# A change to a kernel

A Trainium2 kernel in Tile. Each change is traced through the code before it is run; then its result is given, and at the end why.

## The inputs

From the reference program:

~~~python
D_MODEL = 1024
BATCH = 1
SEQ = 256
DEPTH = 2
MIX_WIDTH = D_MODEL
MLA_HEADS = 8
MLA_V = (MIX_WIDTH // 2) // MLA_HEADS
MLA_NOPE = 64
MLA_ROPE = 32
MLA_Q_LORA = D_MODEL // 4
MLA_KV_LORA = D_MODEL // 8
FOX_HEADS = 8
FOX_HEAD_DIM = (MIX_WIDTH // 2) // FOX_HEADS
FOX_W = FOX_HEADS * FOX_HEAD_DIM
IN_SPLITS = (MLA_Q_LORA, MLA_KV_LORA, MLA_ROPE, FOX_W, FOX_W, FOX_W, FOX_HEADS)
IN_COLS = sum(IN_SPLITS)
Q_BLOCK = 128
ROPE_THETA = 10000.0
D_FF = D_MODEL * 7 // 2
N_EXPERTS = 8
TOP_K = 2
EPS = 1e-6
DEPTH_2 = 1
HEAD_DIM = 64
RWKV_HEADS = 8
RWKV_DIM = RWKV_HEADS * HEAD_DIM
LORA_W = 64
LORA_A = 64
LORA_G = 128
RWKV_COLS = 3 * RWKV_DIM + LORA_W + LORA_A + LORA_G
ATTN_PATTERNS = ((128, 1), (512, 4), (2048, 16))
ATTN_HEADS_PER_GROUP = 4
ATTN_HEADS = ATTN_HEADS_PER_GROUP * len(ATTN_PATTERNS)
ATTN_DIM = ATTN_HEADS * HEAD_DIM
ATTN_COLS = 3 * ATTN_DIM
ATTN_OUT_DIM = ATTN_HEADS_PER_GROUP * HEAD_DIM
ROT_DIM = HEAD_DIM // 4
ROPE_THETA_2 = 500000.0
def setup_inputs(seed=0):
    out = dict(first_inputs(seed))
    for name, value in second_inputs(seed + 1).items():
        if name != "x":
            out[name + "_2"] = value
    return out
def setup_inputs(seed=0):
    import zlib
    import numpy as np
    out = dict(_drawn_inputs(seed))
    spreads = {}
    factors = {'q_norm_g': 3.171,
     'norm1_g_2': 2.999,
     'a_gate0_2': 2.722,
     'gn_w_2': 25.458,
     'gn_b_2': 22.396,
     'q_norm_g_2': 6.99,
     'k_norm_g_2': 8.0,
     'b_merge_2': 6.474,
     'b_router_group_2': 33.715,
     'b_router_expert_2': 38.968,
     'norm2_g_2': 7.449}
    for name, (base, spread) in spreads.items():
        noise = np.random.default_rng([zlib.crc32(name.encode()), seed]).standard_normal(out[name].shape)
        drawn = base * np.exp(spread * noise) if base else spread * noise
        out[name] = jnp.asarray(drawn.astype(out[name].dtype))
    for name, factor in factors.items():
        out[name] = (out[name] * factor).astype(out[name].dtype)
    return out
~~~

## The kernel

This version passes the check below. Parts that the changes do not touch are left out, as marked.

~~~python
import itertools
import math
from contextlib import ExitStack, nullcontext
import numpy as np
import concourse.bass as bass
import concourse.tile as tile
from concourse import mybir
FT = mybir.dt.float32
FR = mybir.dt.float32r
I32 = mybir.dt.int32
AF = mybir.ActivationFunctionType
OP = mybir.AluOpType
AX = mybir.AxisListType
PSUM = bass.MemoryType.PSUM
P = 128
D = 1024
T = 256
NC = D // P
# ... lines 19 to 34 left out
def _consts():
    cols, at, n = [], {}, 0
    def put(name, a):
# ... lines 38 to 41 left out
        at[name] = (n, a.shape[1])
        n += a.shape[1]
        cols.append(a)
# ... lines 45 to 50 left out
def _consts1():
    cols, at, n = [], {}, 0
    def put(name, a):
        nonlocal n
        a = np.asarray(a, np.float32)
        at[name] = (n, a.shape[1])
        n += a.shape[1]
        cols.append(a)
# ... lines 59 to 70 left out
def _consts2():
    cols, at, n = [], {}, 0
    def put(name, a):
        nonlocal n
        a = np.asarray(a, np.float32)
        at[name] = (n, a.shape[1])
        n += a.shape[1]
        cols.append(a)
# ... lines 79 to 84 left out
def _consts4():
    cols, at, n = [], {}, 0
    def put(name, a):
        nonlocal n
        a = np.asarray(a, np.float32)
        at[name] = (n, a.shape[1])
        n += a.shape[1]
        cols.append(a)
# ... lines 93 to 108 left out
    for d in range(2):
        ms = []
        for m in (1, 2, 4, 8, 16):
            same = s32 // (2 * m) == t32 // (2 * m)
            lo, hi = (s32, t32) if d == 0 else (t32, s32)
            ms.append(same & ((lo // m) % 2 == 0) & ((hi // m) % 2 == 1))
# ... lines 115 to 118 left out
def _consts3():
    cols, at, n = [], {}, 0
    def put(name, a):
        nonlocal n
        a = np.asarray(a, np.float32)
        at[name] = (n, a.shape[1])
        n += a.shape[1]
        cols.append(a)
# ... lines 127 to 142 left out
class Ring:
# ... lines 144 to 147 left out
    def add(self, pool, slots, until=None, last=False, width=4096):
        self.sources.insert(len(self.sources) if last else 0, [pool, slots, 0, until, width])
    def plan(self, view, parts):
        self.queue.append((view, parts))
    def pump(self, limit=None):
        while self.issued < len(self.queue) and self.issued != limit:
# ... lines 154 to 162 left out
            self.live.append(view(t))
            self.held.append(src)
# ... lines 165 to 168 left out
    def free(self, n=1, at=0):
        for _ in range(n):
            self.held.pop(at)[2] -= 1
        self.pump()
class Kern:
    def __init__(self, tc, I, out, ctx):
        self.tc, self.nc, self.I, self.out, self.ctx = tc, tc.nc, I, out, ctx
        nc = self.nc
        self.const = ctx.enter_context(tc.tile_pool(name="const", bufs=1))
        self.ringp = ctx.enter_context(tc.tile_pool(name="ring", bufs=NRING))
        self.ring = Ring(nc, nc.sync)
        self.ring.add(self.ringp, NRING, width=4160)
# ... lines 181 to 200 left out
    def vector_rows(self, pool, eng, names, tag="vr"):
        rows = pool.tile([P, P], FT, name="vr", tag=tag, bufs=1)
        r, at = 0, []
        for name in names:
# ... lines 205 to 207 left out
            at.append((name, r, k, a.shape[0] if len(a.shape) > 1 else 1))
            r += k
        return rows, r, at
    def vector_cols(self, psum, rows, r, at, tag="vps"):
# ... lines 212 to 229 left out
    def start(self):
# ... lines 231 to 241 left out
        with tc.tile_pool(name="xld", bufs=2) as xp, tc.tile_pool(name="xps", bufs=2, space=PSUM) as pp:
# ... lines 243 to 255 left out
            self.load_positions(nc.sync, I["positions"], scratch)
            self.rope2 = self.c2.tile([P, 2, T], FT, tag="rope2", name="rope2")
            scratch2 = xp.tile([P, 3, T], FT, tag="rs", name="rs", bufs=2)
            self.load_positions(nc.sync, I["positions_2"], scratch2)
            self.fb = self.b1d.tile([P, 2, 8], FT, name="fb")
            nc.sync.dma_start(out=self.fb, in_=bass.AP(
                tensor=I["fox_forget_b"].tensor, offset=I["fox_forget_b"].offset, ap=[[0, P], [1, 16]]))
            self.ring.pump()
            self.vector_cols(pp, *first)
            self.ada_prep()
            for t in range(NT):
                for c0 in range(0, NC, 4):
                    ps = pp.tile([P, 4, P], FT, name="xps", tag="xps")
                    for c in range(4):
                        nc.tensor.transpose(ps[:, c], xs[t][:, (c0 + c) * P:(c0 + c + 1) * P], self.ident)
                    nc.vector.tensor_copy(self.xT[:, c0:c0 + 4, t * P:(t + 1) * P], ps)
            self.vector_cols(pp, *second)
            self.rope_table(scratch, self.c("invf1"), self.c("sgn1"), self.rope1)
            self.rope_table(scratch2, self.c("invf2"), self.c("sgn2"), self.rope2)
            self.preload(AF.Sqrt, self.rope2[:, 1])
    def stat(self, pool, ps, src, first, last, scale=1.0, tag="sq", bufs=2):
        sq = pool.tile([P, T], FT, tag=tag, name="sq", bufs=bufs)[:, :src.shape[-1]]
        self.nc.scalar.activation(sq, src, AF.Square, scale=scale)
        self.nc.tensor.matmul(ps, self.c("ones"), sq, start=first, stop=last)
    def stat_end(self, r, ps, n, eps):
        self.nc.scalar.activation(r, ps, AF.Sqrt, bias=eps, scale=1.0 / n)
        self.nc.vector.reciprocal(r, r)
    def token_stat(self, pool, sums, c, scale=1.0, tag="sq", bufs=2):
        acc, ps = sums
        sq = pool.tile([P, T], FT, tag=tag, name="sq", bufs=bufs) if c else acc
        self.nc.scalar.activation(sq, self.xT[:, c], AF.Square, scale=scale)
        one = self.c("ones")[:, 0:1]
        if c == NC - 1:
            self.token_sums(ps, acc, one, True, False)
            self.token_sums(ps, sq, one, False, True)
        elif c:
            self.nc.vector.tensor_add(acc, acc, sq)
    def token_sums(self, ps, x, w, first, last):
        for t in range(NT):
            self.nc.tensor.matmul(ps[:, t], x[:, t * P:(t + 1) * P], w, start=first and t == 0, stop=last,
                                  skip_group_check=True)
    def token_rstd(self, r, ps, n, eps):
        self.nc.scalar.activation(r, ps, AF.Sqrt, bias=eps, scale=1.0 / n)
        self.nc.vector.reciprocal(r, r)
    def spread(self, pool, ps, r, tag="ht", bufs=2):
        d = pool.tile([P, T], FT, tag=tag, name="diag", bufs=bufs)
        for t in range(NT):
            dt = d[:, t * P:(t + 1) * P]
            if t:
                self.nc.scalar.activation(dt, self.ident, AF.Copy, scale=r[:, t:t + 1])
            else:
                self.nc.vector.tensor_scalar(dt, self.ident, r[:, t:t + 1], None, op0=OP.mult)
            self.nc.tensor.matmul(ps[:, t * P:(t + 1) * P], self.c("ones"), dt, start=True, stop=True)
        return ps
    def rstd(self, pool, psum, groups, eps):
        G, vec = len(groups), self.nc.vector
        ps = psum.tile([P, G, NT, 1], FT, tag="n", name="rps", bufs=1)
        r = pool.tile([P, G, NT], FT, tag="rstd", name="rstd", bufs=2)
        for i, chunks in enumerate(groups):
            for j, ch in enumerate(chunks):
                sq = pool.tile([P, T], FT, tag="sq", name="sq", bufs=2)
                self.nc.scalar.activation(sq, ch, AF.Square)
                self.token_sums(ps[:, i], sq, self.c("ones")[:, 0:1], i == j == 0, j == len(chunks) - 1)
            self.nc.scalar.activation(r[:, i], ps[:, i, :, 0], AF.Sqrt, bias=eps, scale=1.0 / (P * len(chunks)))
        vec.reciprocal(r, r)
        ps = psum.tile([P, G, T], FT, tag="n", name="rps", bufs=1)
        return [self.spread(pool, ps[:, i], r[:, i]) for i in range(G)]
    def preload(self, func, after=None):
        if after is None:
            self.nc.scalar.activation(self.dummy, self.epst, func)
        else:
            self.nc.scalar.activation(self.dummy, after[:, 0:1], func, bias=self.epst, scale=0.0)
    def rms_mod(self, h, c, g1, shift, r):
        self.nc.vector.scalar_tensor_tensor(h[:, c], self.xT[:, c], g1[:, c:c + 1], r, op0=OP.mult, op1=OP.mult)
        self.nc.scalar.activation(h[:, c], h[:, c], AF.Identity, bias=shift[:, c:c + 1])
    def rms_mod_parts(self, *args):
        for hs in self.rms_mod_iter(*args):
            pass
        return hs
    def rms_mod_iter(self, pool, tmp, psum, g1, shift):
# ... lines 336 to 347 stand in the diff
    def split(self, hi, lo, src):
        self.nc.scalar.activation(hi, src, AF.Copy)
        self.nc.vector.tensor_tensor(lo, src, hi.bitcast(FT), op=OP.subtract)
    def split_w(self, pool, W, n0, m, bufs=4):
        K = W.shape[1]
        parts = [t[:, :K * m].rearrange("p (k m) -> p k m", k=K) for t in self.pair(pool, [P, 1024], "ws", bufs)]
        self.split(*parts, W[:, :, n0:n0 + m])
        return parts
    def product(self, ps, a, b, start, stop, **kw):
        pe = self.nc.tensor
        pe.matmul(ps, a[0], b[0], start=start, stop=False, **kw)
        pe.matmul(ps, a[0], b[1], start=False, stop=False, **kw)
        pe.matmul(ps, a[1], b[0], start=False, stop=stop, **kw)
    def shared(self, ps, i, a, b, start, stop):
        self.product(ps, a, b, start and i == 0, stop, skip_group_check=True)
    def gemm3(self, ps, w, h):
        K = w[0].shape[1]
        for k in range(K):
            self.product(ps, [x[:, k] for x in w], [x[:, k] for x in h], k == 0, k == K - 1)
    def gemm_t(self, ps, W, n0, m, h, ks=None):
        K = W.shape[1]
        for k in range(K):
            self.nc.tensor.matmul(ps, W[:, k, n0:n0 + m], h[:, k], start=(k == 0), stop=(k == K - 1))
    def ada_prep(self):
        nc = self.nc
        self.cpad = self.b1d.tile([P, NC, 32], FT, name="cpad")
        nc.vector.memset(self.cpad, 0.0)
        nc.scalar.activation(self.cpad[:, :, 0], self.vec["c"][0], AF.Silu)
        self.mod = [self.b1c.tile([P, 48], FT, name=f"mod{l}") for l in range(2)]
        self.g1 = [self.b1c.tile([P, 2, NC], FT, name=f"g1_{l}") for l in range(2)]
    def ada_step(self, *args):
        for _ in self.ada_iter(*args):
            pass
    def ada_iter(self, l, j, pool, psum, tag="g", at=0):
        nc = self.nc
# ... lines 383 to 388 stand in the diff
        self.ring.free(at=at)
        row = pool.tile([P, P], FT, tag="arow", name="arow")
        nc.scalar.activation(row, ps[:, :P], AF.Copy)
        yield
        ps2 = psum.tile([P, 512], FT, tag=tag, name="aps2")
        nc.tensor.transpose(ps2[:, :P], row, self.ident)
        self.ada_end(l, j, ps2[:, 0:P:32])
    def ada_sums(self, l, j, W, acc, k0, k1):
        vec = self.nc.vector
        for k in range(k0, k1):
            c = self.cpad[:, k, 0:1]
            if k:
                vec.scalar_tensor_tensor(acc, W[:, k], c, acc, op0=OP.mult, op1=OP.add)
            else:
                vec.tensor_scalar(acc, W[:, k], c, None, op0=OP.mult)
    def ada_sums_end(self, l, j, acc, pool, psum):
        nc = self.nc
        ps = psum.tile([P, 2, P], FT, tag="a", name="aps", bufs=1)
        for g in range(4):
            nc.tensor.matmul(ps[32 * g:32 * g + 32, 0], self.c("ones")[:, :32], acc[:, g * P:(g + 1) * P],
                             start=True, stop=True)
        row = pool.tile([P, P], FT, tag="arow", name="arow")
        nc.scalar.activation(row, ps[:, 0], AF.Copy)
        nc.tensor.transpose(ps[:, 1], row, self.ident)
        self.ada_end(l, j, ps[:, 1, 0:P:32])
    def ada_end(self, l, j, ps):
        nc = self.nc
        nc.vector.tensor_add(self.mod[l][:, 4 * j:4 * j + 4], ps, self.vec["ada_b"][l][:, 4 * j:4 * j + 4])
        for which, (sc, name) in enumerate(((1, "attn_norm_g"), (4, "ffn_norm_g"))):
            if j == 2 * sc + 1:
                nc.vector.scalar_tensor_tensor(self.g1[l][:, which], self.mod[l][:, 8 * sc:8 * sc + 8], 1.0,
                                               self.vec[name][l], op0=OP.add, op1=OP.mult)
    def load_positions(self, eng, positions, s):
        eng.dma_start(out=s[:, 0].bitcast(I32), in_=bass.AP(
            tensor=positions.tensor, offset=positions.offset, ap=[[0, P], [1, T]]))
    def rope_table(self, s, invf, sgn, out):
        nc = self.nc
        pi, ang, k = s[:, 0].bitcast(I32), s[:, 1], s[:, 2]
        nc.vector.tensor_copy(k, pi)
        nc.vector.tensor_scalar(ang, k, invf, None, op0=OP.mult)
        nc.vector.tensor_scalar(k, ang, 1.0 / TWO_PI, None, op0=OP.mult)
        nc.vector.tensor_scalar(k, k, ROUND, None, op0=OP.add)
        nc.vector.tensor_scalar(k, k, -ROUND, None, op0=OP.add)
        nc.vector.scalar_tensor_tensor(ang, k, -PI_A, ang, op0=OP.mult, op1=OP.add)
        nc.vector.scalar_tensor_tensor(ang, k, -PI_B, ang, op0=OP.mult, op1=OP.add)
        nc.vector.tensor_scalar(ang, ang, 3.1415925, -3.1415925, op0=OP.min, op1=OP.max)
        nc.scalar.activation(out[:, 1], ang, AF.Sin)
        nc.scalar.activation(k, ang, AF.Sin, scale=0.5)
        nc.vector.tensor_mul(k, k, k)
        nc.vector.tensor_scalar(out[:, 0], k, -2.0, 1.0, op0=OP.mult, op1=OP.add)
        nc.vector.tensor_scalar(out[:, 1], out[:, 1], sgn, None, op0=OP.mult)
def _spread(n, what):
    m = len(what)
    return {i: what[i * m // n] for i in range(n) if i * m // n != (i + 1) * m // n}
class Block1(Kern):
    ADA0 = 2, 3, 0, 1
    def plan_mixer(self, l, fill, second=lambda: None):
        I = self.I
        w = I["w_in"][l]
        f = lambda t: t[:, :3584].rearrange("p (c n) -> p c n", c=NC)
        self.ring.plan(f, [(lambda t: f(t)[:, :, 0:416], w[:, 0:416].rearrange("(c p) n -> p c n", p=P))])
        second()
        self.ring.plan(
            lambda t: (t[:, :1536].rearrange("p (c n) -> p c n", c=2), t[:, 1536:2560]),
            [(lambda t: t[:, :1536].rearrange("p (c n) -> p c n", c=2),
              I["w_uq"][l].rearrange("(c p) n -> p c n", p=P)),
             (lambda t: t[:, 1536:2560], I["w_ukv"][l])])
        fill(1)
        self.colblocks(w, 416, 928)
        fill(2)
        self.colblocks(w, 928, 1440)
        fill(2)
        self.colblocks(w, 1440, 1960, 520)
        fill(2)
    def out_norm(self, pool, psum, src, g):
        nc = self.nc
        r, = self.rstd(pool, psum, [[src[:, j] for j in range(4)]], self.epst)
        dst = self.pair(pool, [P, 4, T], "on")
        for j in range(4):
            o = pool.tile([P, T], FT, tag="ht", name="on", bufs=2)
            nc.vector.scalar_tensor_tensor(o, src[:, j], g[:, j:j + 1], r, op0=OP.mult, op1=OP.mult)
            self.split(dst[0][:, j], dst[1][:, j], o)
        return dst
    def mixer(self, l, WA, pool, keep, psum, fill):
        nc, ring = self.nc, self.ring
        act, vec, pool_e, pe = nc.scalar, nc.vector, nc.gpsimd, nc.tensor
        mod = self.mod[l]
        def mm(shape, name, tag="sc", bufs=2):
            return psum.tile(shape, FT, tag=tag, name=name, bufs=bufs)
        def g(shape, name):
            return psum.tile(shape, FT, tag="g", name=name)
        if l == 0:
            ps = psum.tile([P, NT, 1], FT, tag="n", name="rps", bufs=1)
            acc = keep.tile([P, T], FT, tag="sqs", name="sqs")
            for c in range(NC):
                self.token_stat(keep, (acc, ps), c)
            self.token_rstd(self.rt[:, 0], ps[:, :, 0], D, self.epst)
        pa, pb = g([P, 2, T], "pa"), g([P, 2, T], "pb")
        w = []
        def pieces(n):
            for _ in range(n):
                k = 2 * len(w)
                if k < 6:
                    w.append(self.split_w(self.wsp, WA[:, k:k + 2], 0, 448, 3))
                else:
                    w.append([pool.tile([P, 2, 512], FR, tag=t, name="ws")[:, :, :448] for t in ("vm", "vf")])
                    self.split(*w[-1], WA[:, k:k + 2, :448])
        def products(k):
            for m, ps in enumerate((pa[:, 0], pa[:, 1], pb[:, 0], pb[:64, 1])):
                self.shared(ps, m % 2, [x[:, k % 2, m * P:min(m * P + P, 448)] for x in w[k // 2]],
# ... lines 499 to 526 stand in the diff
        act.activation(c3[:, 2], pb[:, 0], AF.Copy)
        cos, sin = self.rope1[:, 0], self.rope1[:, 1]
        kr = pool.tile([P, 2, T], FT, tag="rt", name="kr")[:32]
        vec.tensor_mul(kr[:, 0], pb[0:32, 1], cos[0:32])
        vec.tensor_mul(kr[:, 1], pb[32:64, 1], sin[32:64])
        vec.tensor_add(kr[:, 0], kr[:, 0], kr[:, 1])
        k96 = pool.tile([96, 8, T], FT, tag="k96", name="k96")
        pool_e.tensor_copy(k96[64:96], kr[:, 0, None, :].to_broadcast([32, 8, T]))
        WQ, WKV = ring.get()
        wq8 = WQ.rearrange("p c (h n) -> p c h n", h=8)
        wkv8 = WKV.rearrange("p (h n) -> p h n", h=8)
        qw = pool.tile([P, 2, 1024], FT, tag="qw", name="qw")
        kw = pool.tile([P, 512], FT, tag="kw", name="kw")
        v4 = lambda k, o, n: qw[:, k, o:o + 8 * n].rearrange("p (h n) -> p h n", h=8)
        for k in range(2):
            sw = v4(k, 256, 32)
            vec.tensor_copy(v4(k, 0, 32), wq8[:, k, :, 64:96])
            vec.tensor_copy(sw[:, :, 0:16], wq8[:, k, :, 80:96])
            vec.tensor_copy(sw[:, :, 16:32], wq8[:, k, :, 64:80])
            vec.tensor_copy(v4(k, 512, 64), wq8[:, k, :, 0:64])
        vec.tensor_copy(kw.rearrange("p (h n) -> p h n", h=8), wkv8[:, :, 0:64])
        rq, rk = self.rstd(keep, psum, [[c3[:, 0], c3[:, 1]], [c3[:, 2]]], self.epst)
        for j in range(3):
            gn = self.vec["q_norm_g"][l][:, j:j + 1] if j < 2 else self.vec["kv_norm_g"][l]
            vec.scalar_tensor_tensor(c3[:, j], c3[:, j], gn, rq if j < 2 else rk, op0=OP.mult, op1=OP.mult)
        q96 = pool.tile([96, 8, T], FT, tag="q96", name="q96")
        for gr in range(2):
            rt = pool.tile([P, 2, T], FT, tag="rt", name="rt")
            px = mm([P, 2, T], "px")
            for i in range(2):
                for k in range(2):
                    o = 256 * i + P * gr
                    pe.matmul(px[:, i], qw[:, k, o:o + P], c3[:, k], start=(k == 0), stop=(k == 1))
            vec.tensor_mul(rt[:, 0], px[:, 0], cos)
            vec.tensor_mul(rt[:, 1], px[:, 1], sin)
            for j in range(4):
                b = slice(32 * j, 32 * j + 32)
                vec.tensor_add(q96[64:96, 4 * gr + j], rt[b, 0], rt[b, 1])
        for hp in range(4):
            pn = mm([P, 2, T], "pn")
            for k in range(2):
                pe.matmul(pn[:, 0], qw[:, k, 512 + P * hp:512 + P * hp + P], c3[:, k], start=(k == 0), stop=(k == 1))
            pe.matmul(pn[:, 1], kw[:, P * hp:P * hp + P], c3[:, 2], start=True, stop=True)
            for j in range(2):
                act.activation(q96[0:64, 2 * hp + j], pn[64 * j:64 * j + 64, 0], AF.Copy)
                vec.tensor_copy(k96[0:64, 2 * hp + j], pn[64 * j:64 * j + 64, 1])
        vm = pool.tile([P, NT, 512], FT, tag="vm", name="vm")
        for t in range(NT):
            pv = mm([P, 512], "pv")
            pe.matmul(pv, c3[:, 2, t * P:(t + 1) * P], wkv8[:, :, 64:128], start=True, stop=True)
            act.activation(vm[:, t], pv, AF.Copy)
        ring.free()
        fill(1)
        cm = self.c("causal")
        parts = ((0, P, 0, P), (P, 384, P, T))
        def attend(score, V, scale, name, between=lambda: None):
            oT = pool.tile([P, 4, T], FT, tag="oT", name="oT")
            for hp in range(4):
                s = pool.tile([P, 2, 384], FT, tag="s", name="s", bufs=3)
                mx = pool.tile([P, 4, 2, 2], FT, tag="mx", name="mx", bufs=4)
                for j in range(2):
                    ps = mm([P, 512], "sc")
                    for i, (o0, o1, q0, k1) in enumerate(parts):
                        score(ps, 2 * hp + j, o0, o1, q0, k1)
                        vec.tensor_tensor_reduce(s[:, j, o0:o1], ps[:, o0:o1], cm[:, T - k1:], 1.0, NEG,
                                                 op0=OP.add, op1=OP.max, accum_out=mx[:, 0, j, i:i + 1])
                vec.tensor_scalar(mx[:, 1], mx[:, 0], -scale, None, op0=OP.mult)
                for j in range(2):
                    for i, (o0, o1, q0, k1) in enumerate(parts):
                        act.activation(s[:, j, o0:o1], s[:, j, o0:o1], AF.Exp, bias=mx[:, 1, j, i:i + 1], scale=scale,
                                       accum_out=mx[:, 2, j, i:i + 1])
                vec.reciprocal(mx[:, 3], mx[:, 2])
                po = mm([P, 512], "po", "po", 1)
                for j in range(2):
                    hh, b = 2 * hp + j, 64 * j
                    for i, (o0, o1, q0, k1) in enumerate(parts):
                        vec.tensor_scalar(s[:, j, o0:o1], s[:, j, o0:o1], mx[:, 3, j, i:i + 1], None, op0=OP.mult)
                    pt = mm([P, 512], "pt", "pt")
                    for q in range(3):
                        pe.transpose(pt[:, q * P:(q + 1) * P], s[:, j, q * P:(q + 1) * P], self.ident)
# ... lines 607 to 614 left out
            return self.out_norm(keep, psum, oT, self.vec[name][l])
# ... lines 616 to 625 left out
        for dst in (qf, kf):
            W = ring.get()
# ... lines 628 to 634 left out
        W = ring.get()
# ... lines 636 to 642 left out
        pv = [g([P, 512], "fv") for _ in range(NT)]
# ... lines 644 to 658 left out
        act.activation(z[:, 1], z[:, 1], AF.Ln, bias=1.0)
        vec.scalar_tensor_tensor(z[:, 2], z[:, 0], 0.0, z[:, 1], op0=OP.min, op1=OP.subtract)
# ... lines 661 to 664 left out
        f8 = keep.tile([P, T], FT, tag="ht", name="f8", bufs=2)[:8]
# ... lines 666 to 670 left out
        on = attend(fox, vf, 0.125, "fox_out_g", lambda: self.mixer_out(l, on, keep, psum))
        return on
    def mixer_end(self, l, on, pool, psum):
        ps = psum.tile([P, NT, 1], FT, tag="n", name="rps", bufs=1)
        lg = None
        if l:
            vec, sh = self.nc.vector, [P, NC, 8]
            w = pool.tile([P, 2, NC, 8], FT, tag="sq", name="rwg", bufs=2)
            vec.tensor_tensor(w[:, 0], self.rw1, self.g1[l][:, 1, :, None].to_broadcast(sh), op=OP.mult)
# ... lines 680 to 686 left out
        self.mixer_out(l, on, pool, psum, (pool.tile([P, T], FT, tag="sqs", name="sqs"), ps), lg)
# ... lines 688 to 692 left out
    def residual(self, ps, c, g, tok=slice(0, T)):
        x = self.xT[:, c, tok]
        self.nc.vector.scalar_tensor_tensor(x, ps, g[:, c:c + 1], x, op0=OP.mult, op1=OP.add)
    def mixer_out(self, l, on, pool, psum, sums=None, lg=None):
        def stats(c):
            if lg is not None:
                self.token_sums(lg[0], self.xT[:, c], lg[1][:, c], c == 0, c == NC - 1)
            self.token_stat(pool, sums, c)
        W = self.ring.get()
# ... lines 702 to 723 left out
    def ffn(self, l, hs, psum, pool):
        nc, pe = self.nc, self.nc.tensor
        def ada(i):
            if i not in self.ADA:
                yield
                yield
                return
            W = self.ring.get()
            acc = pool.tile([P, 512], FT, tag="acc", name="acc")
            self.ada_sums(*self.ADA[i], W, acc, 0, 4)
            yield
# ... lines 735 to 737 left out
            yield
        hid = self.pair(pool, [P, 28, T], "hid")
        turns = itertools.count()
        def parts(W, n0, m):
            own = next(turns) % 4 == 3
            return self.split_w(pool if own else self.wsp, W, n0, m, 1 if own else 3)
        for n in range(14):
            W = self.ring.get()
            more = ada(n)
            pgs = [psum.tile([P, 2, T], FT, tag="g", name="pg") for _ in range(2)]
# ... lines 748 to 756 left out
            for m in range(2):
# ... lines 758 to 767 left out
                next(more)
# ... lines 769 to 771 left out
        for n in range(7):
            W = self.ring.get()
# ... lines 774 to 779 left out
            for i in range(4):
# ... lines 781 to 791 left out
                if i % 2:
                    next(more)
        self.token_rstd(self.rt[:, 0], sums[1][:, :, 0], D, self.epst)
    def plan_block1(self):
        I = self.I
        def ada(l, j, end=12):
            js = iter(range(j, end))
            def fill(n):
                for _, j in zip(range(n), js):
# ... lines 801 to 806 left out
        for j in self.ADA0[:3]:
# ... lines 808 to 812 left out
        self.plan_mixer(0, ada(0, 4, self.DONE), lambda: ada0(self.ADA0[3]))
# ... lines 814 to 817 left out
    def block1_dense(self, ring1=lambda: None):
        with self.tc.tile_pool(name="b1w", bufs=1) as self.wsp:
            self.dense(ring1)
    def dense(self, ring1):
        tc = self.tc
        def ada(l, j, pool, psum, end=12, tag="g"):
            js = iter(range(j, end))
            def fill(n):
                for _, j in zip(range(n), js):
                    self.ada_step(l, j, pool, psum, tag)
            return fill
        def mix(l):
            with tc.tile_pool(name="b1", bufs=1) as keep, tc.tile_pool(name="ps1", bufs=2, space=PSUM) as psum:
                with tc.tile_pool(name="b1a", bufs=1) as pool:
                    if l == 0:
                        for j in self.ADA0[:3]:
                            self.ada_step(0, j, pool, psum)
                    WA = self.ring.get()
                    on = self.mixer(l, WA, pool, keep, psum, (lambda n: None) if l else ada(0, 4, pool, psum, self.DONE))
                if l:
                    ring1()
                self.mixer_end(l, on, keep, psum)
# ... lines 840 to 842 left out
        with tc.tile_pool(name="b1f", bufs=1) as pool, tc.tile_pool(name="ps1f", bufs=2, space=PSUM) as psum:
            hs = self.rms_mod_parts(pool, pool, psum, self.g1[0][:, 1], self.mod[0][:, 24:32])
            self.ffn(0, hs, psum, pool)
        mix(1)
class Moe(Block1):
# ... lines 848 to 886 left out
    def slots(self, pool, psum, oh, E, between=lambda: None):
# ... lines 888 to 910 left out
    def token_major(self, pool, psum, h):
        nc = self.nc
        ht = pool.tile([P, NT, D], FT, name="htok")
        for c0 in range(0, NC, 4):
            for t in range(NT):
# ... lines 916 to 918 left out
                nc.scalar.copy(ht[:, t, c0 * P:(c0 + 4) * P], ps)
            yield ht
# ... lines 921 to 927 left out
    def moe1(self):
        tc, ring = self.tc, self.ring
        nc, pe, vec, act = self.nc, self.nc.tensor, self.nc.vector, self.nc.scalar
        E, CAP = 8, CAP1
        with ExitStack() as ctx:
            keep = ctx.enter_context(tc.tile_pool(name="m1k", bufs=1))
# ... lines 934 to 942 left out
            parts, todo, slot = [], iter(work), [None]
            def ahead():
                for e, s, n, k in todo:
                    if k == 0:
                        slot[0] = ring.get()
                    parts.append(self.split_w(keep, slot[0][:, k:k + 2], 0, 512, 3) if s < 2 else
                                 self.split_w(keep, slot[0][:, k:k + 1], 0, D, 3))
# ... lines 950 to 952 left out
            with tc.tile_pool(name="m1r", bufs=1) as rp:
                r = self.spread(rp, psum.tile([P, 512], FT, tag="gu", name="rps")[:, :T], self.rt[:, 0])
                h = rp.tile([P, NC, T], FT, tag="h", name="h")
                chunks = iter(range(NC))
                def between():
                    for c in chunks:
                        self.rms_mod(h, c, self.g1[1][:, 1], self.mod[1][:, 24:32], r)
                        return
                oh, m = self.top2(keep, self.lg1, E, between)
                for _ in chunks:
                    assert False
                TM = self.token_major(keep, psum, h)
                next(TM)
                sel, pos = self.slots(keep, psum, oh, E, ahead)
                ht = next(TM)
# ... lines 968 to 974 left out
            def gather(e, c0):
# ... lines 976 to 978 left out
                for c in range(4):
                    for t in range(NT):
                        pe.matmul(ps[:, c], ht[:, t, (c0 + c) * P:(c0 + c + 1) * P], GT[0][:, t],
                                  start=(t == 0), stop=(t == NT - 1))
                self.split(xs[0][:, c0:c0 + 4], xs[1][:, c0:c0 + 4], ps)
            def scatter_table(e):
# ... lines 985 to 993 left out
                late.append((2, transposes))
# ... lines 995 to 1005 left out
            G = self.gates(keep, oh, m, E)
            over = self.most(keep, psum, sel, E)
            for e, s, n, k in work:
                if s < 2 and k == 0:
                    if s == 0:
                        gu = []
                    gu.append(psum.tile([P, 512], FT, tag="gu", name="gu"))
                if s == 2 and n == k == 0:
                    acc = [psum.tile([P, 512], FT, tag="acc", name="acc", bufs=2) for _ in range(2)]
# ... lines 1015 to 1027 left out
                if s == 1 and k == 6:
# ... lines 1029 to 1038 left out
                    late.append((1, transposes))
# ... lines 1040 to 1072 left out
            self.overflow(over, E, CAP, 28, ht, pos, sel, G, self.I["moe_w_gate"][0], self.I["moe_w_up"][0],
                          self.I["moe_w_down"][0], add, again)
    def overflow(self, over, E, cap, nf, ht, pos, sel, G, wg, wu, wd, add, end=None, scale=None):
# ... lines 1076 to 1079 left out
        with tc.If(most > cap):
            with tc.tile_pool(name="ov", bufs=1) as pool, tc.tile_pool(name="ovp", bufs=4, space=PSUM) as psum, \
                    tc.tile_pool(name="ovd", bufs=1, space=bass.MemoryType.DRAM) as dpool:
# ... lines 1083 to 1087 left out
                with tc.For_i(0, E) as e:
# ... lines 1089 to 1092 left out
                    for r in range(passes):
# ... lines 1094 to 1103 left out
                        for c in range(NC):
                            ps = psum.tile([P, 512], FT, tag="f", name="fx")
                            for t in range(NT):
                                pe.matmul(ps[:, :P], ht[:, t, c * P:(c + 1) * P], oh[:, t],
# ... lines 1108 to 1116 left out
                        xs.append(x)
                        gs.append(g)
                        ys.append(y)
                    with tc.For_i(0, nf) as f:
# ... lines 1121 to 1127 left out
                        for r in range(passes):
                            ps = [psum.tile([P, 512], FT, tag="f", name="fh") for _ in range(2)]
# ... lines 1130 to 1144 left out
        return psum.tile([P, NT, 2], FT, tag=tag, name="nps", bufs=bufs)
    def norm_stats(self, pool, sums, c0, **kw):
        for c in range(c0, c0 + 2):
            sq = pool.tile([P, T], FT, name="sq", **kw)
            self.nc.scalar.activation(sq, self.xT[:, c], AF.Square)
            self.token_sums(sums, sq, self.gg[:, c], c == 0, c == NC - 1)
    def norms(self, sums):
# ... lines 1152 to 1157 left out
        act.activation(r, a, AF.Sqrt, bias=self.epst, scale=1.0 / D)
        vec.reciprocal(self.rt, self.rt)
class Block2(Moe):
# ... lines 1161 to 1166 left out
        r, at = 0, {}
# ... lines 1168 to 1183 left out
        cols, rows, r, at = self.vec2
# ... lines 1185 to 1236 left out
    def hsum(self, psum, src, n, name, tag):
        out = []
        for j in range(0, n, 2):
# ... lines 1240 to 1242 left out
            out.append(ps)
# ... lines 1244 to 1249 left out
    def hspread(self, psum, rows, n, name, tag):
        out = []
        for j in range(0, n, 2):
# ... lines 1253 to 1256 left out
            out.append(ps)
        return out
    def rwkv(self, hs, pool, tmp, pg, psum, late):
# ... lines 1260 to 1262 left out
        def tl(shape, tag, bufs=1):
# ... lines 1264 to 1266 left out
        def shifted(W, m, dst, ci):
            ps = pg.tile([P, 512], FT, tag="g", name="sh")
            self.gemm3(ps[:, :T], self.split_w(tmp, W, m * P, P, 2), hs)
# ... lines 1270 to 1274 left out
        W = ring.get()
        xx = tmp.tile([P, 2, T], FT, tag="xx", name="xx")
# ... lines 1277 to 1279 left out
        w0, w1 = (tl([P, 4096], "w", 2) for _ in range(2))
# ... lines 1281 to 1285 left out
        for i, dst in enumerate((r, k, v)):
            W = ring.get()
# ... lines 1288 to 1291 left out
        xw = tmp.tile([64, T], FT, tag="xw", name="xw")
# ... lines 1293 to 1299 left out
        for d in range(2):
            for m in range(4):
                ps = psum.tile([P, 512], FT, tag="n", name="ag")
                pe.matmul(ps[:, :T], UP[64:128, d, m * P:(m + 1) * P], xx[64:128, 0], start=True, stop=True)
                act.activation(a[:, d, m], ps[:, :T], AF.Sigmoid, bias=V["a_gate0_2"][:, 4 * d + m:4 * d + m + 1])
# ... lines 1305 to 1313 left out
        t1 = tmp.tile([P, 4, T], FT, tag="t1", name="t1")
# ... lines 1315 to 1338 left out
        yield
        pool, psum, early, after = late
# ... lines 1341 to 1350 left out
        def te(shape, tag, bufs=1):
            return early.tile(shape, FT, tag=tag, name=tag, bufs=bufs)
        def prep(d, ch, n):
# ... lines 1354 to 1360 left out
            E = te([P, 3, 4, 64], "E")
# ... lines 1362 to 1507 left out
        for n in range(8):
            if n + AHEAD < 8:
                ahead.append(prep(*jobs[n + AHEAD], n + AHEAD))
# ... lines 1511 to 1519 left out
        act.activation(rn, self.hrows(psum, t1, 4, "va", "c"), AF.Sqrt, bias=self.gneps[0:32], scale=1.0 / 64)
# ... lines 1521 to 1528 left out
    def dilated(self, hs, pool, pg, psum):
# ... lines 1530 to 1534 left out
        def tl(shape, tag, bufs=1):
            return pool.tile(shape, FT, tag=tag, name=tag, bufs=bufs)
        qk = []
        for which, gname in (("q", "q_norm_g_2"), ("k", "k_norm_g_2")):
            x = tl([P, 6, T], "aq" + which)
            sq = tl([P, 6, T], "asq")
            for b in range(2):
                W = ring.get()
                first = which == "q" and b == 0
                if first:
                    pq = [pg.tile([P, 2, T], FT, tag="g", name="qp") for _ in range(2)]
# ... lines 1546 to 1561 left out
            act.activation(rn, self.hrows(psum, sq, 6, "an", "n"), AF.Sqrt, bias=self.epst[0:32], scale=1.0 / 64)
# ... lines 1563 to 1573 left out
            qk.append(x)
            yield
        q, k = qk
        v = tl([P, NT, 768], "av")
        for b in range(2):
            W = ring.get()
            pv = [pg.tile([P, 512], FT, tag="g", name="vp") for _ in range(NT)]
# ... lines 1581 to 1589 left out
        yield
# ... lines 1591 to 1593 left out
        for i in (0, 2, 1, 3):
# ... lines 1595 to 1598 left out
                ps = psum.tile([P, NT, T], FT, tag="at", bufs=4, name="as")
# ... lines 1600 to 1611 left out
            for t in range(NT):
                act.activation(s[:, t], s[:, t], AF.Exp, bias=st[:, 0, i, t:t + 1], scale=0.125,
# ... lines 1614 to 1616 left out
            for g in range(3):
                ps = psum.tile([P, 2, T], FT, tag="at", bufs=4, name="apt")
# ... lines 1619 to 1621 left out
                pT.append(tl([P, 2, T], "apT", 3))
                (act.copy if g % 2 else vec.tensor_copy)(pT[g], ps)
            po = psum.tile([P, NT, 64], FT, tag="at", bufs=4, name="apo")
# ... lines 1625 to 1633 left out
            yield
        ps = psum.tile([P, 2, T], FT, tag="at", bufs=4, name="aot")
# ... lines 1636 to 1639 left out
    def merge_gates(self, psum, sg, b0, b1, product):
        nc, ring = self.nc, self.ring
        for b in range(b0, b1):
            W = ring.get()
            for m in range(4):
# ... lines 1645 to 1647 left out
                nc.scalar.activation(sg[:, c], ps, AF.Tanh, bias=self.bm[:, c:c + 1], scale=0.5)
            ring.free()
    def merge(self, psum, pool, rw, sg, psum2):
        nc, vec, ring = self.nc, self.nc.vector, self.ring
        where = itertools.cycle("vk")
        def parts(W, k0, n0, m):
            w = rw.tile([P, 2, 4, m], FR, tag=next(where), name="ws")
# ... lines 1655 to 1663 left out
        ring.free(at=2)
        hi = pool.tile([P, NC, T], FR, tag="h", name="mg")
        for c in range(0, NC, 2):
# ... lines 1667 to 1672 left out
            nc.scalar.activation(hi[:, c:c + 2], m, AF.Copy, scale=0.5)
        ring.free(at=2)
        lo = [x.tile([P, 4, T], FR, tag=t, name="mg1") for x, t in ((rw, "g"), (pool, "yr"))]
        for c in range(0, NC, 2):
            vec.scalar_tensor_tensor(lo[c // 4][:, c % 4:c % 4 + 2], sg[:, c:c + 2], 0.5, hi[:, c:c + 2].bitcast(FT),
                                     op0=OP.mult, op1=OP.subtract)
        r = self.spread(pool, psum2.tile([P, 512], FT, name="r1")[:, :T], self.rt[:, 0], "ya", 1)
        for c in range(NC):
            vec.scalar_tensor_tensor(self.xT[:, c], self.xT[:, c], self.fg[:, 0, c:c + 1], r, op0=OP.mult, op1=OP.mult)
        self.preload(AF.Sqrt, hi[:, NC - 1].bitcast(FT))
        sums = pool.tile([P, T], FT, tag="c2", name="sqs"), psum2.tile([P, NT, 1], FT, name="rps")
        lg = psum2.tile([P, NT, 36], FT, name="pl")
        def stats(c):
            self.token_sums(lg, self.xT[:, c], self.rw2[:, c], c == 0, c == NC - 1)
            self.token_stat(pool, sums, c, tag="ya", bufs=1)
        for n, W in enumerate(WO):
            for m in range(4):
                c = 4 * n + m
                ps = psum.tile([P, 512], FT, tag="g", name="w2")
                for k in range(NC):
                    if k % 4 == 0:
                        w = parts(W, k, m * P, P)
                    self.product(ps[:, :T], (w[:, 0, k % 4], w[:, 1, k % 4]), (hi[:, k], lo[k // 4][:, k % 4]),
                                 k == 0, k == NC - 1)
                vec.tensor_add(self.xT[:, c], self.xT[:, c], ps[:, :T])
# ... lines 1698 to 1705 left out
    def block2_mix(self, right, left):
        tc = self.tc
        rw = self.rw = left.enter_context(tc.tile_pool(name="rw", bufs=1))
        with ExitStack() as ctx:
# ... lines 1710 to 1715 left out
            B = ctx.enter_context(ExitStack())
# ... lines 1717 to 1719 left out
            with ExitStack() as A:
                pa = A.enter_context(tc.tile_pool(name="b2pa", bufs=2, space=PSUM))
                da = A.enter_context(tc.tile_pool(name="da", bufs=1))
                h = self.b2.tile([P, NC, T], FT, tag="h", name="h")
                hs = self.pair(da, [P, NC, T], "hs")
                with tc.manual_schedule():
                    r = self.spread(da, pg.tile([P, 512], FT, tag="g", name="rps")[:, :T], self.rt[:, 1], "diag", 1)
                    for c in range(NC + 1):
                        if c < NC:
                            self.nc.vector.scalar_tensor_tensor(h[:, c], self.xT[:, c], self.fg[:, 1, c:c + 1],
# ... lines 1730 to 1734 left out
                for _ in self.dilated(hs, da, pg, pa):
                    pass
                R = self.rwkv(hs, rw, da, pg, pa, late)
                next(R)
                self.merge_gates(pg, sg, 0, GATES, lambda ps, W, n: self.gemm3(
                    ps, self.split_w(da, W, n, P, 2), hs))
            late.append(B.enter_context(tc.tile_pool(name="rwj", bufs=1)))
            late.append(B.enter_context(tc.tile_pool(name="b2pd", bufs=2, space=PSUM)))
            E = B.enter_context(ExitStack())
            late.append(E.enter_context(tc.tile_pool(name="rwe", bufs=1)))
            self.ringz = right.enter_context(ExitStack())
            def slots(n):
                self.ring.add(self.ringz.enter_context(tc.tile_pool(name="ringz", bufs=n, side="right")), n)
# ... lines 1748 to 1752 left out
            late.append(after)
# ... lines 1754 to 1757 left out
            for _ in R:
                pass
# ... lines 1760 to 1786 left out
    def moe2(self):
        tc, ring = self.tc, self.ring
        nc, pe, vec, act = self.nc, self.nc.tensor, self.nc.vector, self.nc.scalar
        E, CAP, NQ = 32, CAP2, 8
        with ExitStack() as ctx:
            keep = ctx.enter_context(tc.tile_pool(name="m2k", bufs=1))
# ... lines 1793 to 1795 left out
            self.xtok = self.xT.rearrange("p c t -> p (c t)").rearrange("p (t d) -> p t d", t=NT)
            ht = keep.tile([P, NT, D], FT, name="htok")
            rows = []
            for t in range(NT):
                for c0 in range(0, NC, 4):
                    ps = psum.tile([P, 512], FT, tag="acc" if t else "gu2", name="htp", bufs=2)
                    for c in range(4):
                        pe.transpose(ps[:, c * P:(c + 1) * P], self.xT[:, c0 + c, t * P:(t + 1) * P], self.ident)
                    act.activation(ht[:, t, c0 * P:(c0 + 4) * P], ps, AF.Copy, scale=self.rt[:, 0, t:t + 1])
                    rows.append((self.xtok[:, t, c0 * P:(c0 + 4) * P], ps))
# ... lines 1806 to 1810 left out
            m = keep.tile([P, NT], FT, name="gm")
            w = keep.tile([P, NT, 4], FT, name="gw4")
            og = keep.tile([P, NT, 4], FT, name="og")
            ix = keep.tile([P, NT], FT, name="gi")
# ... lines 1815 to 1821 left out
            le = keep.tile([P, NT, 4, 8], FT, name="le")
            vec.tensor_tensor(le, lg[:, :, 4:36].rearrange("p t (g e) -> p t g e", g=4),
                              og[:, :, :, None].to_broadcast([P, NT, 4, 8]), op=OP.add)
            oh, mm = self.top2(keep, le.rearrange("p t g e -> p t (g e)"), E)
            sel, pos = self.slots(keep, psum, oh, E)
# ... lines 1827 to 1838 left out
            def gather(x, GT, c0, n=4):
                ps = psum.tile([P, n, P], FT, tag="gu", name="xps")
                for c in range(n):
                    for t in range(NT):
                        pe.matmul(ps[:, c], ht[:, t, (c0 + c) * P:(c0 + c + 1) * P], GT[:, t],
# ... lines 1844 to 1873 left out
            for q in range(NQ):
                ps = [psum.tile([P, 512], FT, tag="gu2", name="gu2", bufs=2) for _ in range(2)]
                for s in range(2):
                    for k in range(0, NC, 2):
                        if q == s == 0 and k < 6:
                            gather(x, GT, k + 2, 2)
                        W = ring.get()
# ... lines 1881 to 1885 left out
                    if s == 0 and q == 0:
                        vec.tensor_tensor(w, lg4, m[:, :, None].to_broadcast([P, NT, 4]), op=OP.subtract)
                        act.activation(w, w, AF.Exp)
                        gp = keep.tile([P, NT], FT, name="gp")
                        vec.tensor_reduce(gp, w, axis=AX.X, op=OP.add)
                        vec.reciprocal(gp, gp)
                        G = self.gates(keep, oh, mm, E, scale=gp)
                        over = self.most(keep, psum, sel, E)
# ... lines 1894 to 1909 left out
                acc = [psum.tile([P, 512], FT, tag="acc", name="acc", bufs=2) for _ in range(2)]
# ... lines 1911 to 1915 left out
                if q + 1 < NQ:
                    for f in range(4):
                        W = ring.get()
# ... lines 1919 to 1928 left out
                else:
                    for o in range(2):
                        for f in range(0, 4, 2):
                            W = ring.get()
# ... lines 1933 to 1947 left out
            self.overflow(over, E, CAP, 4, ht, pos, sel, G, self.I["w_gate_2"][0], self.I["w_up_2"][0],
                          self.I["w_down_2"][0], add, lambda *_: [write(o) for o in range(2)], scale=g2)
def program(tc, I, out):
    with ExitStack() as ctx:
        K = Block2(tc, I, out, ctx)
        K.plan_block1()
        n0 = len(K.ring.queue)
        K.plan_moe1()
        n1 = len(K.ring.queue)
        K.plan_b2()
        K.plan_b2b()
        K.plan_b2c()
        K.plan_moe2()
        K.xT = K.const.tile([P, NC, T], FT, name="xT")
        with ExitStack() as C2:
            K.c2 = C2.enter_context(tc.tile_pool(name="c2", bufs=1, side="right"))
            with tc.tile_pool(name="b1c", bufs=1) as K.b1c:
                with ExitStack() as X:
                    K.ring.add(X.enter_context(tc.tile_pool(name="ringx", bufs=2, side="right")), 2, n1, True, 4160)
                    def ring1():
                        K.ring.add(X.enter_context(tc.tile_pool(name="ringy", bufs=3, side="right")), 3, n1)
                        K.ring.pump()
                    with tc.tile_pool(name="b1d", bufs=1) as K.b1d:
                        K.start()
                        K.block1_dense(ring1)
                    with tc.manual_schedule():
                        K.moe1()
            K.ring.sources = [s for s in K.ring.sources if s[3] is None]
            with ExitStack() as L2:
                K.block2_mix(C2, L2)
                with tc.manual_schedule():
                    K.moe2()
# ... lines 1980 to 1987 left out
def kernel(**inputs):
# ... lines 1989 to 2001 left out
    for i, (shape, dtype) in enumerate(_OUTS):
        dt = _mybir.dt.from_np(_np.dtype(dtype))
        outs.append(nc.dram_tensor(f"out_{i}_dram", shape, dt, kind="ExternalOutput").ap())
# ... lines 2005 to 2008 left out
~~~

## The check

Each version is built for the chip and then run in the instruction-level simulator with its race detector on. The run must end, and the outputs must be finite and agree with the reference within bounds. A version can fail by a data race, a semaphore race, a deadlock, NaN or inf, wrong values, a read of memory that it has not written, or a refusal by the build. The simulator fills memory that was never written with NaN and refuses most reads of bytes that still belong to an earlier tile. Tile gives a tile its slot at its first write; tiles of one tag take their slots in the order in which the code first writes them, while other ready work may be reordered; a deadlock over slots is found when the kernel is built.

## Change 1, to the kernel above

~~~diff
--- before.py
+++ after.py
@@ -336,12 +336,18 @@
         nc = self.nc
         r = self.spread(tmp, psum.tile([P, 512], FT, tag="n", name="rps", bufs=1)[:, :T], self.rt[:, 0])
         hi, lo = self.pair(pool, [P, NC, T], "hs")
-        for c in range(NC):
-            t = tmp.tile([P, T], FT, tag="ht", name="ht", bufs=2)
-            nc.vector.scalar_tensor_tensor(t, self.xT[:, c], g1[:, c:c + 1], r, op0=OP.mult, op1=OP.mult)
-            nc.scalar.activation(hi[:, c], t, AF.Identity, bias=shift[:, c:c + 1])
-            nc.vector.scalar_tensor_tensor(lo[:, c], t, shift[:, c:c + 1], hi[:, c].bitcast(FT),
-                                           op0=OP.add, op1=OP.subtract)
+        ts = []
+        for c in range(NC + 1):
+            if c < NC:
+                ts.append(tmp.tile([P, T], FT, tag="ht", name="ht", bufs=2))
+                nc.vector.scalar_tensor_tensor(ts[c], self.xT[:, c], g1[:, c:c + 1], r, op0=OP.mult, op1=OP.mult)
+            if c:
+                b = c - 1
+                nc.vector.scalar_tensor_tensor(lo[:, b], ts[b], shift[:, b:c], hi[:, b].bitcast(FT),
+                                               op0=OP.add, op1=OP.subtract)
+            yield hi, lo
+            if c < NC:
+                nc.scalar.activation(hi[:, c], ts[c], AF.Identity, bias=shift[:, c:c + 1])
             yield hi, lo
     def pair(self, pool, shape, tag, bufs=1):
         return [pool.tile(shape, FR, tag=tag + x, name=tag + x, bufs=bufs) for x in "hl"]
@@ -383,6 +389,8 @@
         W = self.ring.get()
         ps = psum.tile([P, 512], FT, tag=tag, name="aps")
         for k in range(NC):
+            if k == NC // 2:
+                yield
             for g in range(4):
                 nc.tensor.matmul(ps[32 * g:32 * g + 32, :P], self.cpad[:, k], W[:, k, g * P:(g + 1) * P],
                                  start=(k == 0), stop=(k == NC - 1))
@@ -499,28 +507,31 @@
                             [x[:, k] for x in hs], k == 0, k == NC - 1)
         with self.tc.manual_schedule() if l == 0 else nullcontext():
             H = self.rms_mod_iter(pool, keep, psum, self.g1[l][:, 0], mod[:, 0:8])
-            for _ in range(4):
+            A = self.ada_iter(0, self.ADA0[3], keep, psum, "sc", at=1) if l == 0 else iter(())
+            K = iter(range(NC))
+            def some(n, f, it):
+                for _, k in zip(range(n), it):
+                    f(k)
+            for _ in range(9):
                 hs = next(H)
             vec.tensor_copy(WA[:, :, 416:432], WA[:, :, 400:416])
             vec.tensor_copy(WA[:, :, 432:448], WA[:, :, 384:400])
-            pieces(2)
-            if l == 0:
-                A = self.ada_iter(0, self.ADA0[3], keep, psum, "sc", at=1)
-                next(A)
-            for k in range(1):
-                products(k)
-            for _ in A if l == 0 else ():
+            next(A, None)
+            pieces(1)
+            some(1, products, K)
+            next(A, None)
+            pieces(1)
+            some(1, products, K)
+            for _ in A:
                 pass
-            for _ in range(2):
+            for _ in range(4):
                 next(H)
             pieces(1)
-            for k in range(1, 4):
-                products(k)
-            for _ in range(2):
-                next(H)
+            some(2, products, K)
+            for _ in H:
+                pass
             pieces(1)
-            for k in range(4, NC):
-                products(k)
+            some(NC, products, K)
         ring.free()
         c3 = pool.tile([P, 3, T], FT, tag="c3", name="c3")
         act.activation(c3[:, 0:2], pa, AF.Copy)
~~~

### Trace

1. Inventory.
- Hunk 1 (`rms_mod_iter`): a list `ts` of "ht" tiles (bufs=2), `c` running 0..8, `lo` delayed by one chunk, and two yields per trip. It touches `hi`, `lo`, `shift`, `g1` and the PSUM "n" tile `r`.
- Hunk 2 (`ada_iter`): an extra yield at `k == 4`, in the middle of the accumulation into `aps`.
- Hunk 3 (`mixer`): `A` is created earlier, an iterator `K` feeds `products` through `some`, and new counts are used for `next(H)`, `pieces` and `next(A, None)`.

2. Generator by hand.
- c=0: `ts[0]` is written; yield 1; `hi[0]`; yield 2.
- c=1: `ts[1]`, then `lo[0]` from `ts[0]`, `shift[:, 0:1]` and `hi[0]`; yield 3; `hi[1]`; yield 4.
- c=4: `ts[4]`, `lo[3]`; yield 9; `hi[4]`; yield 10.
- c=8: only `lo[7]` with `shift[:, 7:8]`; yields 17 and 18, with no activation.

All eight hi and lo chunks are produced. The slice `b:c` is one column because c = b+1, so it is still a [P, 1] scalar. Vector operands are `ts` and `hi` in SBUF for `lo`, and `xT` with `r` in PSUM for `ts`; that is one PSUM tensor input, which is legal.

3. Does the two-slot "ht" tag survive having `ts[c]` written before `lo[c-1]`? `ts[2]` needs the slot of `ts[0]`. The accessors of `ts[0]` are its write, `hi[0]` (end of trip 0) and `lo[0]` (trip 1), all written before trip 2. At c=7, `ts[7]` takes over from `ts[5]`, last read by `lo[5]` in trip 6. Two live tiles suffice. The diagonal that `spread` puts in the same tag is last read by its matmuls, before `ts[0]`. Neither waits on anything later.

4. Could `lo[b]` read `hi[b]` early? `nc.scalar.activation(hi[:, c], ts[c], ...)` closes trip b and `lo[b]` is in trip b+1. The dependency runs from ScalarE to VectorE in program order, and Tile puts the semaphore. The arithmetic is t+shift-hi, as before.

5. Who writes `shift`? `ADA0 = 2, 3, 0, 1`. The first three steps run before `mixer` and fill mod columns 8:12, 12:16 and 0:4; `g1` is made at j == 3. Columns 4:8 come from `A` with j=1, through `ada_end`. The question is whether any of columns 4..7 is read before `A` ends. Nine `next(H)` calls stop at yield 9. The `hi` chunks done are 0..3 and the `lo` chunks are 0..3, whose highest column is `shift[:, 3:4]`. `ts[4]` reads `xT`, `g1` and `r` only. `hi[4]`, the first read of column 4, comes after yield 9, on the first `next(H)` of `range(4)`. That follows `for _ in A: pass`, which runs `self.ada_end`. Ten calls would have read too early; nine is the last safe count.

6. Does `A` end properly for l == 0? The first `next(A, None)` does `ring.get()`, allocates `aps` and issues k=0..3. The second issues k=4..7, `ring.free(at=1)` and the `arow` copy, then stops at the old yield. The `for` does the transpose into `aps2` and `ada_end`. For l == 1, `A` is `iter(())`, so `next(A, None)` returns None and the loop is empty.

7. The ring: `WA` is held at index 0 and A's W at index 1. Between A's get and its `free(at=at)`, only `pieces` and `products` run, and neither gets nor frees. The plan puts `second()` right after the `WA` entry, so the get order matches. The pumped DMA reuses a slot only after its accessors, all eight k of ada matmuls, already written.

8. Does interleaving damage accumulation? `aps` lies in tag "sc", `pa` and `pb` in "g", `r` in "n". PSUM tiles are padded to banks, so all differ. The Trainium skill's PSUM page says a `first_mm` clears bits only in its own bank across the quadrants written. The start of `products(0)` therefore touches the banks of `pa` and `pb` and leaves the partial sums of `aps` at k=0..3 standing. Within `aps`, the four g groups lie in different quadrants, each started once at k=0. In `pa`, `shared` starts only for i == 0 at k == 0, and the bits of that bank are not cleared again.

9. `some` and `K`: `zip(range(n), it)` asks `range` first, so when range ends no element of `K` is lost. The calls give products 0; 1; 2,3; then 4..7 by `some(NC, ...)`, where `K` runs out. Each k from 0 to 7 occurs once, with k == 0 first and k == 7 last, so start and stop flags are right.

10. Are pieces ready? `pieces` is called 1+1+1+1 = 4 times. `w[0]` precedes products 0 and 1; `w[1]` precedes 2 and 3; `w[2]` and `w[3]` precede 4..7. The first three take the three "ws" pairs of `wsp`, the fourth takes "vm" and "vf", as `if k < 6` demands. No wsp slot is reused within the loop. The `WA` columns 416:448 are copied before the first piece. Chunks of `hs` needed by products 0..3 are complete at yield 9; 4..7 are complete after `for _ in H`.

11. Deadlock under `manual_schedule` for l == 0:
- PE order: ada k0-3, products 0, ada k4-7, products 1, transpose, products 2-3, 4-7.
- ScalarE order: hi 0-3, split w0, `arow`, split w1, `hi[4]` and onward.
- VectorE order: ts4, lo3, WA copies, lo of w0, lo of w1, `ada_end`, ts5, lo4 and onward.

`arow` waits on ada k4-7, which stands behind products 0, which waits on split w0; that is earlier on both engines. Split w1 stands behind `arow` but is first needed by products 2. `aps` and `aps2` take the two "sc" slots. `arow` in `keep` has one tile here. Every wait points to something written earlier.

12. Other callers: `ada_step` drains `ada_iter` whatever the yield count; `rms_mod_parts` drains `H` and returns the same pair. In `ffn`'s use the tags are unchanged. The body of `products` is left out in part, but its visible tail indexes `hs` by k. The new names `K`, `ts` replace nothing read in the printed lines of those functions. No tile grows, so space is unchanged.

13. Weighing: no fault was found. The riskiest new access is the read of shift columns 4..7 after more steps of `H`; it is closed by `for _ in range(9)` stopping before `hi[4]` and by `for _ in A: pass` ahead of the next `next(H)`. The second is the split `aps` group, closed by its separate bank. The forecast is a pass; the remaining doubt lies in left-out lines.

Verdict before the run: it passes the check (chance of passing: 95 in 100).

### Result

The version passed the check.

## Why change 1 passed

A near version read memory that it had not written, or went out of bounds:

~~~text
RuntimeError: Attempt to read data for sbuf tensor mod0_132 (id: 30) accessed memory that's uninitialized
~~~

From that version to this one:

~~~diff
--- before.py
+++ after.py
@@ -342,9 +342,11 @@
                 ts.append(tmp.tile([P, T], FT, tag="ht", name="ht", bufs=2))
                 nc.vector.scalar_tensor_tensor(ts[c], self.xT[:, c], g1[:, c:c + 1], r, op0=OP.mult, op1=OP.mult)
-                nc.scalar.activation(hi[:, c], ts[c], AF.Identity, bias=shift[:, c:c + 1])
             if c:
                 b = c - 1
                 nc.vector.scalar_tensor_tensor(lo[:, b], ts[b], shift[:, b:c], hi[:, b].bitcast(FT),
                                                op0=OP.add, op1=OP.subtract)
+            yield hi, lo
+            if c < NC:
+                nc.scalar.activation(hi[:, c], ts[c], AF.Identity, bias=shift[:, c:c + 1])
             yield hi, lo
     def pair(self, pool, shape, tag, bufs=1):
@@ -511,5 +513,5 @@
                 for _, k in zip(range(n), it):
                     f(k)
-            for _ in range(5):
+            for _ in range(9):
                 hs = next(H)
             vec.tensor_copy(WA[:, :, 416:432], WA[:, :, 400:416])
@@ -523,6 +525,6 @@
             for _ in A:
                 pass
-            next(H)
-            next(H)
+            for _ in range(4):
+                next(H)
             pieces(1)
             some(2, products, K)
~~~

The fragile place is the bias `shift[:, c:c + 1]` of chunk 4. For layer 0, `A` runs `ada_iter` with `self.ADA0[3]`, which is 1, and its `ada_end` writes columns 4:8 of `mod0`. The steps before it wrote 8:12, 12:16 and 0:4.

The near version had one yield per trip and issued the `hi` activation before it. Its five calls under `range(5)` ran trips 0 to 4, so `hi[4]` read column 4 before `A` had finished. That fits "Attempt to read data for sbuf tensor mod0_132". The message names neither instruction nor column, but this is the only early read of those columns that the three listed hunks remove.

Here `yield hi, lo` stands before the activation. Nine calls give two yields in each of trips 0 to 3 and the first yield of trip 4. `ts[4]` and `lo[3]` are issued and `hi[4]` is not; the highest column read is 3. `for _ in A: pass` reaches `ada_end` before the next `next(H)`.

The deciding rule comes from the code and the message: Tile orders a read after writes already issued, and cannot supply one that the program issues later.

The trace in hindsight. The forecast was right. Step 5 decided it: nine calls stop at the first yield of trip 4, and "Ten calls would have read too early" is the same read that broke the near version. One remark in step 12 is false: `products` is not left out in part, since the listing prints it whole. That does not touch the verdict. The recount agrees: 18 yields in all, products taken as 0; 1; 2,3; 4..7, four pieces, and two yields in `ada_iter`. Step 12 rested partly on callers not printed in full; the pass settles that for the simulator. How the changed order runs on a chip is not run.

To carry over. When a producer is moved relative to a generator that reads its output column by column, count the yields by hand and find the exact operation at which the last call before the producer stops, including which side of the yield the read stands on.
